# A change to a kernel

A Trainium2 kernel in raw Bass. Each change is traced through the code before it is run; then its result is given, and at the end why.

## The inputs

From the reference program:

~~~python
D_MODEL = 2048
BATCH = 1
SEQ = 256
DEPTH = 1
D_MIX = D_MODEL
HEAD_DIM = 128
ATT_HEADS = (D_MIX // 2) // HEAD_DIM
D_ATT = ATT_HEADS * HEAD_DIM
D_RNN = D_MIX - D_ATT
RNN_BLOCKS = 8
RNN_BLOCK = D_RNN // RNN_BLOCKS
CONV_WIDTH = 4
LRU_C = 8.0
Q_BLOCK = 128
COL_Q = 0
COL_K = COL_Q + D_ATT
COL_V = COL_K + D_ATT
COL_F = COL_V + D_ATT
COL_RX = COL_F + ATT_HEADS
COL_RG = COL_RX + D_RNN
D_IN_PROJ = COL_RG + D_RNN
N_GROUPS = 4
EXPERTS_PER_GROUP = 8
N_EXPERTS = N_GROUPS * EXPERTS_PER_GROUP
TOP_K_INNER = 2
D_EXPERT = D_MODEL // 8
D_PLE = 256
FORGET_BIAS_INIT = 2.0
EPS = 1e-6
N_HEADS_DIFF = 6
N_HEADS_MOBA = 4
N_HEADS_DIL = 6
N_SELF_HEADS = N_HEADS_DIFF + N_HEADS_MOBA + N_HEADS_DIL
W_DIFF = N_HEADS_DIFF * HEAD_DIM
W_MOBA = N_HEADS_MOBA * HEAD_DIM
W_DIL = N_HEADS_DIL * HEAD_DIM
MIX_WIDTH = W_DIFF + W_MOBA + W_DIL
DIFF_QK_DIM = HEAD_DIM // 2
MOBA_BLOCK = 256
MOBA_TOPK = 3
MOBA_Q_CHUNK = 64
DIL_PAIRS = ((128, 1), (512, 4), (2048, 16))
N_MEM = 256
def setup_inputs(seed=0):
    out = dict(first_inputs(seed))
    for name, value in second_inputs(seed + 1).items():
        if name != "x":
            out[name + "_2"] = value
    return out
def setup_inputs(seed=0):
    import zlib
    import numpy as np
    out = dict(_drawn_inputs(seed))
    spreads = {}
    factors = {'mix_norm': 3.053,
     'q_norm': 5.334,
     'k_norm': 5.74,
     'b_rec_gate': 8.0,
     'b_in_gate': 8.0,
     'ple_norm': 8.0,
     'g_mix_2': 3.879,
     'diff_lambda_2': 5.557,
     'diff_subln_2': 6.719,
     'g_cross_2': 8.0,
     'g_mem_2': 8.0,
     'g_ffn_2': 4.649,
     'conv_b_2': 31.081,
     'g_final_2': 7.756}
    for name, (base, spread) in spreads.items():
        noise = np.random.default_rng([zlib.crc32(name.encode()), seed]).standard_normal(out[name].shape)
        drawn = base * np.exp(spread * noise) if base else spread * noise
        out[name] = __import__('jax').numpy.asarray(drawn.astype(out[name].dtype))
    for name, factor in factors.items():
        out[name] = (out[name] * factor).astype(out[name].dtype)
    return out
~~~

## The kernel

This version passes the check below. Parts that the changes do not touch are left out, as marked.

~~~python
import math
from contextlib import ExitStack
import numpy as np
import concourse.bass as bass
from concourse import mybir
F32 = mybir.dt.float32
F32R = mybir.dt.float32r
BF16 = mybir.dt.bfloat16
I32 = mybir.dt.int32
ALU = mybir.AluOpType
ACT = mybir.ActivationFunctionType
AX_X = mybir.AxisListType.X
P = 128
# ... lines 14 to 17 left out
HEADS1 = 8
# ... lines 19 to 24 left out
N_SELF = N_DIFF + N_MOBA + N_DIL
# ... lines 26 to 63 left out
NORM2 = 8
# ... lines 65 to 73 left out
class Count:
# ... lines 75 to 81 left out
    def at(self, k=0, div=1, mul=1):
        v = (self.n + k) // div * mul
        if self.i is None:
            return v
        assert self.per % div == 0
        turn = self.per // div * mul
        return self.i * turn + (v - self.start * turn)
def program(nc, I, out):
    ctx = ExitStack()
    with ctx:
        def sb(name, shape, dt=F32):
            return ctx.enter_context(nc.sbuf_tensor(name, shape, dt))
        def sem(name):
            return ctx.enter_context(nc.semaphore(name))
        h = sb("h", [P, TT, D])
        vec = sb("vec", [P, N_VEC])
        ident = sb("ident", [P, P])
        mean = sb("mean", [P, P])
        eps = sb("eps", [P, 1])
        warm = sb("warm", [P, 1])
        lam = sb("lam", [P, 8])
        gain_q = sb("gain_q", [P, KT])
        ss = sb("ss", [P, TT])
        ss_parts = sb("ss_parts", [P, 2, TT])
        rms = sb("rms", [P, TT])
        rstd2 = sb("rstd2", [P, 2, TT])
# ... lines 108 to 114 stand in the diff
        size = (nc.sbuf_usable_end - base) // 32 * 32 - 64
        def at(name, kb, shape, dt=F32):
            off = int(kb * 1024)
            assert off + (2 if dt == BF16 else 4) * int(np.prod(shape[1:])) <= size, (name, off, shape, size)
            return nc.alloc_sbuf_tensor_at(name, shape, dt, offset=base + off)
        raw = at("raw", 0, [P, RING, CHUNK])
        wlo = at("wlo", 0, [P, RING, CHUNK], F32R)
        whi = at("whi", 32, [P, RING, CHUNK], F32R)
        mw = at("mw", 0, [P, 2 * RING, CHUNK])
        xhl = at("xhl", 64, [P, 2, KT, S], F32R)
        xh, xl = xhl[:, 0, :, :], xhl[:, 1, :, :]
        xg = at("xg", 64, [P, 2, KT, 2 * P])
        xT = at("xT", 64, [P, KT, S])
        junk_f = at("junk_f", 66, [P, TT, 1536])
# ... lines 129 to 135 left out
        qk1 = at("qk1", 0, [P, 16, S])
        sq1 = at("sq1", 16, [P, 16, S])
        v1 = at("v1", 16, [P, TT, 1024])
        rxp = at("rxp", 32, [P, RNN_T, 4 + S])
        a_t = at("a_t", 32, [P, RNN_T, S])
        rxc = at("rxc", 41, [P, RNN_T, S])
        gel = at("gel", 49, [P, RNN_T, S])
        r_t = at("r_t", 57, [P, RNN_T, S])
        i_t = at("i_t", 65, [P, RNN_T, S])
        w_rec = at("w_rec", 73, [P, RNN_T, P])
        w_ing = at("w_ing", 77, [P, RNN_T, P])
        negsel = at("negsel", 81, [P, HEADS1, P])
        causal = at("causal", 85, [P, S])
        c_cum = at("c_cum", 86, [P, S])
# ... lines 150 to 159 stand in the diff
        den = at("den", 76, [P, 2, 512])
        z_f = at("z_f", 69, [8, S])
        z_n = at("z_n", 70, [8, S])
        z_y = at("z_y", 71, [8, S])
        z_z = at("z_z", 72, [8, S])
        z_q = at("z_q", 57, [8, S])
        z_s = at("z_s", 58, [8, S])
        z_1 = at("z_1", 59, [8, S])
        t1 = [at("sneg1", 57, [P, 2, 512]), at("e1", 61, [P, 2, 512]), at("pt1", 65, [P, 2, 512])]
        rt_raw = at("rt_raw", 73, [P, KT * N_ROUTER + 92])
        rt_hi = at("rt_hi", 76, [P, KT * N_ROUTER + 92], F32R)
        rt_lo = at("rt_lo", 79, [P, KT * N_ROUTER + 92], F32R)
        lgT = at("lgT", 16, [P, S])
        lg = at("lg", 17, [P, TT, N_ROUTER])
# ... lines 174 to 221 left out
        bias = at("bias", 48, [P, N_SELF, S])
# ... lines 223 to 251 left out
        ps = [ctx.enter_context(nc.psum_tensor(f"ps{b}", [P, 512], F32)) for b in range(2)]
        wide_banks = dict(score=[acc[b][:, k * 512:(k + 1) * 512] for b in range(2) for k in range(2)], probs=tp, outs=ps)
        beside_blocks = dict(score=ps, probs=tp[0:1], outs=tp[1:2])
# ... lines 255 to 277 left out
        sq_ready, ms_mm, ms_root, qk_ready = sem("sq_ready"), sem("ms_mm"), sem("ms_root"), sem("qk_ready")
        inv_ready, inv_hi, inv_lo, inv_mm = (sem(n) for n in ("inv_ready", "inv_hi", "inv_lo", "inv_mm"))
# ... lines 280 to 456 left out
        def _(pool):
# ... lines 458 to 471 left out
            pool.dma_start(negsel[:, :, :], I["negsel"]).then_inc(late_in, 16)
# ... lines 473 to 478 left out
            pool.wait_ge(o_lo, HEADS1)
# ... lines 480 to 491 left out
            pool.dma_start(bias[:, :, :], diagonals).then_inc(b_in, 16)
            pool.wait_ge(o_mm, HEADS1 + 1)
# ... lines 494 to 501 left out
        M1 = HEADS1
# ... lines 503 to 516 left out
        AT = [dict(units=HEADS1, comps=[1] * HEADS1, causal=True, m0=0, u0=0, t=t1, held=2, **beside_blocks),
              dict(units=N_SELF, comps=comps2, causal=True, m0=M1, u0=HEADS1, t=t2, held=2, **beside_blocks),
              dict(units=N_MEM_HEADS, comps=[1] * N_MEM_HEADS, causal=False, m0=M1 + M2, u0=HEADS1 + N_SELF, t=t3, held=4,
                   score=[acc[1 - V_BANK][:, 0:512], acc[1 - V_BANK][:, 512:1024], ps[0], ps[1]], probs=tp, outs=ps)]
# ... lines 521 to 536 left out
        last_sum = [tp[0][:, :], tp[1][:, :], ps[0][:, :], ps[1][:, :], acc[1][:, 0:512], acc[1][:, 512:1024], ps[0][:, :], ps[1][:, :]]
        slots_tp = [tp[0], tp[1], ps[1]]
# ... lines 539 to 544 left out
        def _(pe):
# ... lines 546 to 548 left out
            def three(o, wh, wl, ah_, al_, first, last, weights_stationary):
# ... lines 550 to 552 left out
                for j, (w, a) in enumerate(pairs):
                    lhsT, rhs = (w, a) if weights_stationary else (a, w)
                    mm = pe.matmul(o, lhsT, rhs, start=first and j == 0, stop=last and j == 2, skip_group_check=True)
# ... lines 556 to 567 left out
            def both_terms(out, wh, wl, ahl, k, first, last, tiles):
                for ct in range(tiles):
                    pe.matmul(out(ct).rearrange("p (m n) -> p m n", m=2), wh[:, ct * P:ct * P + P], ahl[:, :, k, :], start=first,
                              stop=False, skip_group_check=True)
                for ct in range(tiles):
                    mm = pe.matmul(out(ct)[:, S:2 * S], wl[:, ct * P:ct * P + P], ahl[:, 0, k, :], start=False, stop=last,
                                   skip_group_check=True)
# ... lines 575 to 643 left out
            def spread_rows():
                pe.wait_ge(n_diag, spreads.n + 1)
                for t in range(TT):
                    mm = pe.matmul(ps[1][:, t * P:t * P + P], mean[:, :], diag[:, t, :], start=True, stop=True,
                                   skip_group_check=True)
                mm.then_inc(n_spread, 1)
                spreads.n += 1
            def run_in(count):
                for _ in range(count):
                    pe.matmul(ps[0][:, 0:P], mean[:, :], mean[:, :], start=True, stop=True, skip_group_check=True)
# ... lines 654 to 683 left out
            def scored(a, s, operands, scores_extra=None):
                A = AT[a]
                for c in range(A["comps"][s]):
# ... lines 687 to 692 left out
                    for t, (c0, c1, _) in enumerate(spans(A)):
                        w = c1 - c0
                        mm = pe.matmul(o[:, c0:c1], q[:, t * P:t * P + P], k[:, 0:w], start=True,
                                       stop=scores_extra is None, skip_group_check=True)
# ... lines 697 to 709 left out
            def valued(a, u, v):
# ... lines 711 to 717 left out
                if A["causal"]:
                    pe.matmul(o[:, 0:S], v(0), pt[:, 0:S], start=True, stop=False, skip_group_check=True)
                    mm = pe.matmul(o[:, P:S], v(1), pt[:, S:S + P], start=False, stop=True, skip_group_check=True)
                else:
                    pe.matmul(o[:, 0:S], v(0), pt[:, 0:S], start=True, stop=False, skip_group_check=True)
                    mm = pe.matmul(o[:, 0:S], v(1), pt[:, S:2 * S], start=False, stop=True, skip_group_check=True)
# ... lines 724 to 742 left out
            pe.matmul(ps[0][0:N_SELF, 0:384], tab[:, :], onehot[:, :], start=True, stop=True).then_inc(b_mm, 1)
# ... lines 744 to 748 left out
            for t in range(RNN_T):
                if t >= 2:
                    pe.wait_ge(gate_read, t - 1)
                pe.matmul(ps[t % 2][:, 0:S], w_rec[:, t, :], rxc[:, t, :], start=True, stop=True, skip_group_check=True)
                pe.matmul(ps[t % 2][:, S:2 * S], w_ing[:, t, :], rxc[:, t, :], start=True, stop=True,
                          skip_group_check=True).then_inc(gate_mm, 1)
            with pe.Fori(1, 4) as j:
                n.enter(j, 8, 1)
                bl.enter(j, 2, 1)
                features(xhl)
                n.leave(3)
                bl.leave(3)
            pe.wait_ge(f_split, 1)
            for k in range(KT):
                mm = three(tp[0][:, 0:S], f_hi[:, k * 8:k * 8 + P], f_lo[:, k * 8:k * 8 + P], xh[:, k, :], xl[:, k, :],
# ... lines 764 to 787 stand in the diff
                if c < 6:
                    qk_spread(c + 2)
            tokens(current, before=means)
            tokens(current, before=spreads_on)
            pe.wait_ge(c_ready, 1)
            pe.wait_ge(late_in, 48)
            def minus_c(u, o, w):
                return pe.matmul(o, negsel[:, u, :], c_cum[:, 0:w], start=False, stop=True, skip_group_check=True)
            rg_out, rg = [], Count()
            def rg_blocks(s, half):
                for _ in range(FILL1[s] - 1 if half else 1):
                    c = rg.n % 4
                    if c == 0:
                        rg_out.append(take())
                    feature_chunk(rg_out[-1], xhl, c)
                    rg.n += 1
            pe.wait_ge(qk_ready, 8)
            attend(0, lambda u, c: (qk1[:, u, :], qk1[:, HEADS1 + u, :]),
                   lambda u: lambda kt: v1[:, kt, u * P:u * P + P], minus_c, rg_blocks)
            def mix1(k):
                if k < HEADS1:
                    return o1[:, 0, k, :], o1[:, 1, k, :]
                return rnn_h[:, k - HEADS1, :], rnn_l[:, k - HEADS1, :]
            def mix1_ready(c):
                if c < HEADS1 // 2:
# ... lines 813 to 826 left out
            for k in range(KT):
# ... lines 828 to 830 left out
                mm = three(ps[0][:, 0:S], rt_hi[:, w], rt_lo[:, w], xh[:, k, :], xl[:, k, :], k == 0, k == KT - 1, True)
            mm.then_inc(rt_mm, 1)
            pe.wait_ge(rt_copy, 1)
            for t in range(TT):
                mm = pe.transpose(ps[1][:, t * P:t * P + P], lgT[:, t * P:t * P + P], ident[:, :])
# ... lines 836 to 842 left out
            pe.matmul(ps[0][:, 0:32], tri_b[:, :], taken[:, 0, :], start=True, stop=True, skip_group_check=True)
            pe.matmul(ps[0][:, 32:64], ones_b[:, :], taken[:, 0, :], start=True, stop=False, skip_group_check=True)
            pe.matmul(ps[0][:, 32:64], tri_b[:, :], taken[:, 1, :], start=False, stop=True, skip_group_check=True)
            pe.matmul(ps[0][:, 64:96], ones_b[:, :], taken[:, 0, :], start=True, stop=False, skip_group_check=True)
            pe.matmul(ps[0][:, 64:96], ones_b[:, :], taken[:, 1, :], start=False, stop=True,
                      skip_group_check=True).then_inc(rank_mm, 1)
# ... lines 849 to 858 left out
            def gather(q, k):
# ... lines 860 to 862 left out
                for j in range(2):
                    for m in range(2 * TT):
                        mm = pe.matmul(o[:, j * 2 * P:(j + 1) * 2 * P], x_k[m // TT][:, m % TT, 2 * k + j, :], g_quad[:, q % 2, m % TT, :],
                                       start=m == 0, stop=m == 2 * TT - 1, skip_group_check=True)
# ... lines 867 to 869 left out
            def scatter(g, k):
# ... lines 871 to 874 left out
                pe.matmul(o[:, :], GT[:, g % 2, q], yh[:, cs], start=True, stop=False, skip_group_check=True)
                pe.matmul(o[:, :], GT[:, g % 2, q], yl[:, cs], start=False, stop=True, skip_group_check=True).then_inc(t_done, 1)
            def transpose(g):
# ... lines 878 to 882 left out
                for t in range(TT):
                    mm = pe.matmul(o[:, S + t * P:S + (t + 1) * P], G[:, t, pair_cols(g)], ident_b[:, :], start=True,
                                   stop=True, skip_group_check=True)
                mm.then_inc(t_done, 1)
            def weights():
                o = use()
                for g in range(PAIRS):
                    for m in range(3 * TT):
                        mm = pe.matmul(o[:, 2 * g:2 * g + 2], G[:, m % TT, pair_cols(g)], c3[:, m // TT, m % TT, 2 * g:2 * g + 2],
                                       start=m == 0, stop=m == 3 * TT - 1, skip_group_check=True)
                mm.then_inc(t_done, 1)
            def gate_up(g, c):
# ... lines 895 to 902 left out
                for k in range(8):
                    for e in range(2):
                        r = slice(64 * e, 64 * e + 64)
                        x_e = xg[:, g // 2 % 2, c % 2 * 8 + k, g % 2 * P + 64 * e:g % 2 * P + 64 * e + 64]
                        mm = pe.matmul(ps[0][r, c // 2 * 256:c // 2 * 256 + 256], x_e,
                                       mw[:, s0 + 2 * e + k // 4, k % 4 * 256:(k % 4 + 1) * 256], start=c % 2 == 0 and k == 0,
                                       stop=c % 2 == 1 and k == 7, skip_group_check=True)
                mm.then_inc(w_used, 1)
            def down(g, j):
# ... lines 912 to 921 left out
                for c in range(2):
                    for b in range(2):
                        for e in range(2):
                            r = slice(64 * e, 64 * e + 64)
                            n5 = slice(b * 512, b * 512 + 512)
                            mm = pe.matmul(acc[c][r, n5], hid_t[:, j, r], mw[:, s0 + 2 * e + c, n5], start=j == 0, stop=j == 1,
                                           skip_group_check=True)
# ... lines 929 to 959 left out
            with pe.If(count > 0):
                pe.wait_ge(y_ready, 2 * PAIRS + 2)
                after_steps(pe)
                for k in range(KT // 2):
                    if k >= 2:
                        pe.wait_ge(ov_act, k - 1)
                    for j in range(2):
                        for t in range(TT):
                            pe.matmul(tp[k % 2][:, j * S + t * P:j * S + (t + 1) * P], x_hi[:, t, 2 * k + j, :], ident_r[:, :],
                                      start=True, stop=False, skip_group_check=True)
                            mm = pe.matmul(tp[k % 2][:, j * S + t * P:j * S + (t + 1) * P], x_lo[:, t, 2 * k + j, :], ident_r[:, :],
                                           start=False, stop=True, skip_group_check=True)
                    mm.then_inc(ov_pe, 1)
                pe.wait_ge(ov_act, KT // 2)
                with pe.Fori(0, count) as i:
                    for m in range(2):
                        pe.wait_ge(ov_in, i * 48 + (16 * m + 16))
                        for ht in range(2):
                            for k in range(KT):
                                mm = pe.matmul(ps[m][:, ht * S:(ht + 1) * S], ov_w[:, k, ht * P:(ht + 1) * P], xT[:, k, :],
                                               start=k == 0, stop=k == KT - 1, skip_group_check=True)
# ... lines 981 to 985 left out
                    for k in range(8):
                        if k >= 2:
                            pe.wait_ge(ov_dve, i * OV_DVE + k)
                        for m in range(2):
                            mm = pe.matmul(acc[0][:, k % 2 * 512:k % 2 * 512 + 512],
                                           hid_o[:, m * S + k % 2 * P:m * S + k % 2 * P + P],
                                           w2[:, m * D + k // 2 * 512:m * D + k // 2 * 512 + 512], start=m == 0, stop=m == 1,
                                           skip_group_check=True)
# ... lines 994 to 996 left out
            def last_scatter(k):
# ... lines 998 to 1002 left out
                pe.matmul(last_sum[k], GT[:, (PAIRS - 1) % 2, q], yh[:, cs], start=True, stop=False, skip_group_check=True)
                pe.matmul(last_sum[k], GT[:, (PAIRS - 1) % 2, q], yl[:, cs], start=False, stop=True,
                          skip_group_check=True).then_inc(last_done, 1)
# ... lines 1006 to 1027 left out
            def mixed_chunk(c):
# ... lines 1029 to 1032 left out
                else:
                    pe.wait_ge(o_lo, HEADS1 + 2 * c + 2)
# ... lines 1035 to 1040 left out
                        continue
                    b = bl.n - at2 - 1
                    if b < 0 or i == END2[b]:
                        out_2[:] = [take()]
                        b += 1
                    c = i - (END2[b - 1] if b else 0)
                    if BLOCKS2[b][0] == QK:
                        feature_chunk(out_2[0], xhl, c)
                    else:
                        token_chunk(out_2[0], current, c)
                    if n.n - n2 == END2[-1]:
                        out_2.clear()
            def projected(s, half):
                for blocks, u in ((SCORES2, s), (VALUES2, s - 2)):
                    if half == (blocks is VALUES2) and u in blocks:
# ... lines 1056 to 1062 stand in the diff
                    m = M1 + N_DIFF + s
                    pe.wait_ge(o_sq, 2 * g + 2)
                    pe.wait_ge(s_max, m)
                    pe.matmul(ps[(m + 1) % 2][:, :], mean[:, :], qk2[:, N_DIFF + 2 * g:N_DIFF + 2 * g + 2, :].rearrange("p a b -> p (a b)"),
                              start=True, stop=True, skip_group_check=True).then_inc(ms_mm, 1)
                projections(FILL2[s] // 2 if half else (FILL2[s] + 1) // 2)
            projections(FIRST2)
            attend(1, operands2, lambda u: lambda kt: v2[:, kt, V_TILE[u] * P:V_TILE[u] * P + P], None, beside_heads, projected)
            for c in (6, 7):
                mixed_chunk(c)
            pe.wait_ge(mem_in, 32)
            tokens(mixed, before=beside(mem, lambda g: None))
            tokens(mixed)
            def mem_rows(c):
                if c == 6:
# ... lines 1078 to 1109 left out
            tokens(heads3, 2, lambda c: pe.wait_ge(o_lo, HEADS1 + N_SELF + 2 * c + 2))
# ... lines 1111 to 1132 left out
        def _(act):
# ... lines 1134 to 1138 left out
            def split(k):
# ... lines 1140 to 1145 left out
                act.activation(whi[:, m % RING, :], raw[:, m % RING, :], ACT.Copy).then_inc(hi_ready, 1)
# ... lines 1147 to 1150 left out
            def own(ins):
                ins.then_inc(act_step, 1)
                steps.n += 1
# ... lines 1154 to 1156 left out
            def norm_rows(src, junk):
# ... lines 1158 to 1162 left out
                act.activation(rms[:, :], ss[:, :], ACT.Sqrt, bias=eps[:, 0:1], scale=1.0 / D).then_inc(n_rms, 1)
            def early_rows(junk):
                act.activation(junk, h[:, 0, 0:1536], ACT.Square, accum_out=ss_parts[:, 0, 0:1]).then_inc(n_early, 1)
            def late_rows(junk):
# ... lines 1167 to 1170 left out
                act.activation(rms[:, :], ss[:, :], ACT.Sqrt, bias=eps[:, 0:1], scale=1.0 / D).then_inc(n_rms, 1)
            def norm_part(hi, g):
                k = norms.n
                act.wait_ge(n_tp, 8 * k + g + 1)
                for j in range(2):
                    kt = 2 * g + j
                    o = act.activation(hi[:, kt, :], tp[g % 2][:, j * S:(j + 1) * S], ACT.Copy,
# ... lines 1178 to 1192 left out
            def exps(a, s):
                A = AT[a]
                sneg, e, _ = A["t"]
                for c in range(A["comps"][s]):
# ... lines 1197 to 1201 left out
                    for t, (c0, c1, _) in enumerate(spans(A)):
                        o = act.activation(dst[:, c0:c1], sneg[:, m % 2, c0:c1], ACT.Exp,
                                           bias=stat[:, m % 2, t:t + 1], scale=-1.0,
                                           accum_out=stat[:, m % 2, 2 + t:3 + t])
                    o.then_inc(s_exp, 1)
            def copied(a, u):
# ... lines 1208 to 1213 left out
                act.activation(pt[:, u % A["held"], 0:w], bank(A, "probs", u)[:, 0:w], ACT.Copy).then_inc(pt_copy, 1)
# ... lines 1215 to 1227 left out
            act.activation(warm[:, :], eps[:, :], ACT.Copy)
# ... lines 1229 to 1234 left out
                    split(g // 2 + 1)
                elif g == 7:
                    consume(1)
            norm_parts(xh, first_splits)
            consume(3)
            for i in range(4):
                act.wait_ge(x_in[i], 32)
            norm_rows(h, hs[:, 0, :])
            consume(4)
            consume(8)
            bl.n += 4
            act.wait_ge(lam_y, 1)
            act.activation(lru_t[:, 1, :], lru_t[:, 0, :], ACT.Exp, scale=-1.0).then_inc(lam_e, 1)
            act.wait_ge(lam_dot, 2)
# ... lines 1249 to 1255 stand in the diff
                act.activation(r_t[:, t, :], ps[t % 2][:, 0:S], ACT.Sigmoid, bias=col(V_BREC + t))
                act.activation(i_t[:, t, :], ps[t % 2][:, S:2 * S], ACT.Sigmoid, bias=col(V_BIN + t)).then_inc(gate_read, 1)
            def decay(b):
                two_t = slice(2 * b, 2 * b + 2)
                act.wait_ge(la_ready, b + 1)
                act.activation(a_t[:, two_t, :], r_t[:, two_t, :], ACT.Exp, scale=-1.0)
                act.activation(r_t[:, two_t, :], r_t[:, two_t, :], ACT.Tanh).then_inc(a_ready, 1)
            def root(b):
                two_t = slice(2 * b, 2 * b + 2)
                act.wait_ge(lru_q, b + 1)
                act.activation(r_t[:, two_t, :], r_t[:, two_t, :], ACT.Sqrt).then_inc(lru_root, 1)
            def squares(b):
                for c in range(2):
                    act.wait_ge(acc_free[bl.n % 2], bl.n // 2 + 1)
                    bl.n += 1
                act.activation(sq1[:, 4 * b:4 * b + 4, :], qk1[:, 4 * b:4 * b + 4, :], ACT.Square).then_inc(sq_ready, 1)
# ... lines 1272 to 1275 left out
            consume(4)
            root(0)
            decay(1)
            consume(4)
            squares(1)
            root(1)
            consume(4)
            decay(2)
            consume(4)
            squares(2)
            root(2)
            decay(3)
            consume(4)
            root(3)
            squares(3)
# ... lines 1291 to 1301 stand in the diff
                act.wait_ge(o_mm, u + 1)
                act.activation(o1[:, 0, u, :], bank(AT[0], "outs", u)[:, 0:S], ACT.Copy).then_inc(o_hi, 1)
            def gelu(tiles, blocks):
                for _ in range(blocks):
                    act.wait_ge(acc_free[bl.n % 2], bl.n // 2 + 1)
                    bl.n += 1
                act.activation(gel[:, tiles, :], gel[:, tiles, :], ACT.Gelu_apprx_tanh).then_inc(gel_ready, 1)
            def rg_blocks(s, half):
                consume(FILL1[s] - 1 if half else 1)
                if half and s == HEADS1:
                    gelu(slice(0, 6), 3)
            attend(0, out1, rg_blocks)
            act.wait_ge(rnn_ready, 1)
            act.activation(rnn_h[:, 0:6, :], gel[:, 0:6, :], ACT.Copy).then_inc(rnn_hi, 1)
            gelu(slice(6, 8), 1)
            act.wait_ge(rnn_ready, 2)
            act.activation(rnn_h[:, 6:8, :], gel[:, 6:8, :], ACT.Copy).then_inc(rnn_hi, 1)
# ... lines 1319 to 1321 left out
            act.activation(rt_hi[:, :], rt_raw[:, :], ACT.Copy).then_inc(rt_e, 1)
            consume(8)
            act.wait_ge(p_in, 16)
            act.activation(pT_h[:, :, :], pT[:, :, :], ACT.Copy).then_inc(rt_e, 1)
# ... lines 1326 to 1331 left out
            act.activation(warm[:, :], eps[:, :], ACT.Sqrt)
# ... lines 1333 to 1339 left out
            act.activation(lgT[:, :], ps[0][:, 0:S], ACT.Copy).then_inc(rt_copy, 1)
            def embedded(b):
                act.wait_ge(chunk_used, n.n + 1)
                act.activation(upb[:, :, b * 512:(b + 1) * 512], acc[bl.n % 2][:, :].rearrange("p (t n) -> p t n", t=TT),
                               ACT.Copy).then_inc(acc_free[bl.n % 2], 1)
# ... lines 1345 to 1347 left out
            for t in range(TT):
                act.activation(x_hi[:, t, :, :], h[:, t, :].rearrange("p (q k) -> p k q", k=KT), ACT.Copy,
# ... lines 1350 to 1358 left out
            def quad_slots(q):
                act.activation(g_quad[:, q % 2, :, :], G[:, :, q * 2 * P:(q + 1) * 2 * P], ACT.Copy).then_inc(quad_ready, 1)
            def gathered(q, k):
                act.wait_ge(t_done, tu.n + 1)
                b = tu.n % 3
                for j in range(2):
                    o = act.activation(xg[:, q % 2, 2 * k + j, :], slots_tp[b][:, j * 2 * P:(j + 1) * 2 * P], ACT.Copy,
# ... lines 1366 to 1368 left out
            def evict(g):
                act.wait_ge(w_ready, 1)
                act.wait_ge(w_used, STEPS * (g + 1))
                for b in range(2):
                    act.activation(yh[:, b * 1024:(b + 1) * 1024], acc[b][:, :], ACT.Copy,
                                   scale=w_slot[:, g:g + 1]).then_inc(y_hi, 1)
            def transposed(g):
                b = tu.n % 3
                act.wait_ge(t_done, tu.n + 1)
                act.activation(hid_t[:, :, :].rearrange("p a b -> p (a b)"), slots_tp[b][:, 0:S], ACT.Copy).then_inc(hid_lo, 1)
                act.activation(GT[:, g % 2, :], slots_tp[b][:, S:2 * S], ACT.Copy).then_inc(t_read[b], 1)
# ... lines 1380 to 1393 left out
            for g in range(PAIRS):
# ... lines 1395 to 1401 left out
                act.activation(sg[:, g % 2, :], ps[0][:, 0:256], ACT.Silu).then_inc(silu_ready, 1)
# ... lines 1403 to 1409 left out
            def evict_last():
                for k in range(4):
# ... lines 1412 to 1415 left out
                    act.activation(yh[:, k * 512:(k + 1) * 512], acc[k // 2][:, k % 2 * 512:k % 2 * 512 + 512], ACT.Copy,
# ... lines 1417 to 1423 left out
            with act.If(count > 0):
                after_steps(act)
                for k in range(KT // 2):
                    act.wait_ge(ov_pe, k + 1)
                    for j in range(2):
                        o = act.activation(xT[:, 2 * k + j, :], tp[k % 2][:, j * S:(j + 1) * S], ACT.Copy,
                                           scale=gain_q[:, 2 * k + j:2 * k + j + 1])
                    o.then_inc(ov_act, 1)
                with act.Fori(0, count) as i:
                    act.wait_ge(ov_pe, i * OV_PE + (OV_X + 1))
                    act.activation(sg.rearrange("p a b -> p (a b)"), ps[0][:, :], ACT.Silu).then_inc(ov_act, 1)
# ... lines 1435 to 1458 left out
            norms.n += 1
            h_done()
            norm_rows(h, hs[:, 0, :])
            consume(6)
            bl.n += 20
            def out2(u):
                q, k = tiles2(u)
                act.wait_ge(o_mm, HEADS1 + u + 1)
                if u < N_DIFF:
                    act.wait_ge(o_lo, HEADS1 + u + 1)
                    act.activation(qk2[:, k, :], qk2[:, q, :], ACT.Square).then_inc(o_sq, 1)
                else:
                    act.activation(qkr[:, k, :], bank(AT[1], "outs", u)[:, 0:S], ACT.Copy).then_inc(o_hi, 1)
            def beside_heads(s, half):
# ... lines 1473 to 1479 stand in the diff
                    act.wait_ge(qk_ready, 8 + g)
                    act.activation(qkr[:, N_DIFF + 2 * g - 2:N_DIFF + 2 * g, :], qk2[:, 2 * g - 2:2 * g, :], ACT.Copy).then_inc(rnn_hi, 1)
                consume(FILL2[s] // 2 if half else (FILL2[s] + 1) // 2)
            consume(FIRST2)
            attend(1, out2, beside=beside_heads)
            consume(2)
            norm_parts(xh, lambda g: consume(1))
            act.wait_ge(mem_in, 32)
            norm_rows(mem, junk_a[:, :])
            consume(16)
            bl.n += 4
            norm_parts(hh_, lambda g: consume(1))
            h_done()
            norm_rows(h, junk_c[:, 0, :])
            consume(8)
            bl.n += 5
            def out3(u):
                act.wait_ge(o_mm, HEADS1 + N_SELF + u + 1)
                act.activation(hh_[:, u, :], bank(AT[2], "outs", u)[:, 0:S], ACT.Copy).then_inc(o_hi, 1)
# ... lines 1499 to 1513 left out
            def hidden2(dst, first=False):
# ... lines 1515 to 1527 left out
                act.activation(dst, af[:, :, :], ACT.Copy).then_inc(a_hi, 1)
# ... lines 1529 to 1542 left out
            for b in range(4):
                if b < 3:
                    consume(FF_T // 2)
                else:
# ... lines 1547 to 1549 left out
                    act.activation(warm[:, :], eps[:, :], ACT.Sqrt)
# ... lines 1551 to 1556 left out
            act.activation(h[:, 1, 0:1536], h[:, 1, 0:1536], ACT.Copy,
                           scale=rstd2[:, (rows.n - 1) % 2, 1:2]).then_inc(fin_scaled, 1)
        @block.vector
        def _(dve):
# ... lines 1561 to 1565 left out
            def split(k):
# ... lines 1567 to 1570 left out
                dve.tensor_tensor(wlo[:, m % RING, :], raw[:, m % RING, :], whi[:, m % RING, :],
                                  ALU.subtract).then_inc(lo_ready, 1)
# ... lines 1573 to 1576 left out
            def own(ins):
                ins.then_inc(dve_step, 1)
                steps.n += 1
            def mine():
                dve.wait_ge(dve_step, steps.at())
# ... lines 1582 to 1584 left out
            def norm_rows(src, junk, spread=True):
# ... lines 1586 to 1590 left out
                dve.reciprocal(rstd2[:, k % 2, :], rms[:, :]).then_inc(n_inv, 1)
# ... lines 1592 to 1600 left out
            def late_rows(junk, early):
# ... lines 1602 to 1610 left out
                dve.reciprocal(rstd2[:, k % 2, :], rms[:, :]).then_inc(n_inv, 1)
            def take_rows():
                spreads.n += 1
                dve.wait_ge(n_spread, spreads.n)
                own(dve.tensor_scalar(rowR[:, :], ps[1][:, 0:S], float(P), None, ALU.mult))
# ... lines 1616 to 1632 left out
            def norm_part(hi, lo, g):
                k = norms.n
                dve.wait_ge(n_hi, 8 * k + g + 1)
                for j in range(2):
                    kt = 2 * g + j
                    o = dve.scalar_tensor_tensor(lo[:, kt, :], tp[g % 2][:, j * S:(j + 1) * S],
                                                 col(V_GAIN + k * KT + kt), hi[:, kt, :], ALU.mult, ALU.subtract)
# ... lines 1640 to 1658 left out
            def log1p(y, z, q, s, r):
                own(dve.tensor_scalar(z, y, 2.0, None, ALU.add))
                mine()
                own(dve.reciprocal(z, z))
# ... lines 1663 to 1707 left out
            def finish(A, u, f, e, sneg):
# ... lines 1709 to 1711 left out
                for c in range(2 if two_c else 1):
                    own(dve.reciprocal(rsum[:, (m + c) % 2, :], stat[:, (m + c) % 2, 2:4]))
                mine()
                if two_c:
                    own(dve.tensor_scalar(rsum[:, (m + 1) % 2, :], rsum[:, (m + 1) % 2, :], lam[:, 5:6], None, ALU.mult))
                for t, (c0, c1, _) in enumerate(spans(A)):
                    d = e[:, u % A["held"], c0:c1]
                    o = dve.tensor_scalar(d, d, rsum[:, m % 2, t:t + 1], None, ALU.mult)
                    if two_c:
                        own(o)
                if two_c:
                    mine()
                    for t, (c0, c1, _) in enumerate(spans(A)):
                        d = e[:, u % A["held"], c0:c1]
                        o = dve.scalar_tensor_tensor(d, sneg[:, (m + 1) % 2, c0:c1], rsum[:, (m + 1) % 2, t:t + 1], d,
                                                     ALU.mult, ALU.add)
                o.then_inc(p_ready, 1)
            own(dve.memset(eps[:, :], EPS))
# ... lines 1730 to 1738 stand in the diff
                if g == 1:
                    split(0)
                    split(1)
                elif g in (3, 5):
                    split(g // 2 + 1)
                elif g == 7:
                    consume(1)
            norm_parts(xh, xl, first_splits)
            consume(3)
            for i in range(4):
                dve.wait_ge(x_in[i], 32)
            dve.wait_ge(ident_in, 16)
            norm_rows(h, hs[:, 1, :])
            consume(4)
# ... lines 1753 to 1779 left out
            dve.scalar_tensor_tensor(frev[:, :], ps[0][0:N_SELF, 0:384], iscale[:, 0:1], addend[:, :],
# ... lines 1781 to 1796 left out
            own(dve.tensor_tensor(lam[:, 4:5], lam[:, 2:3], lam[:, 3:4], ALU.subtract))
# ... lines 1798 to 1802 left out
            dve.tensor_tensor(f_lo[:, :], f_raw[:, :], f_hi[:, :], ALU.subtract).then_inc(f_split, 1)
# ... lines 1804 to 1810 left out
            def one_less(b):
# ... lines 1812 to 1817 left out
                own(dve.reciprocal(d, d))
# ... lines 1819 to 1854 left out
            scan(3)
            def values(b):
                dve.wait_ge(chunk_used, n.n)
                dve.tensor_tensor(v1[:, :, b * 512:(b + 1) * 512], acc[bl.n % 2][:, :].rearrange("p (t n) -> p t n", t=TT),
                                  by_token(0, 512), ALU.mult).then_inc(acc_free[bl.n % 2], 1)
                bl.n += 1
            consume(4)
            dve.wait_ge(f_done, 1)
            own(dve.tensor_tensor(z_f[:, :], tp[0][0:8, 0:S], rowR[0:8, :], ALU.mult))
            mine()
            own(dve.tensor_scalar(z_f[:, :], z_f[:, :], vec[0:8, V_BF:V_BF + 1], None, ALU.add))
            mine()
            own(dve.tensor_scalar(z_n[:, :], z_f[:, :], -1.0, None, ALU.mult))
            mine()
# ... lines 1869 to 1883 stand in the diff
                dve.wait_ge(inv_mm, i + 1)
                two_h = qk1[:, 2 * g:2 * g + 2, :].rearrange("p a b -> p (a b)")
                dve.scalar_tensor_tensor(two_h, two_h, qg[:, 0:1] if g < 4 else col(V_KN), ps[i % 2][:, :],
                                         ALU.mult, ALU.mult).then_inc(qk_ready, 1)
                if i == 2:
                    n.n -= 1
                    values(0)
                    n.n += 1
            consume(2)
            values(1)
            def out1(u):
                dve.wait_ge(o_hi, u + 1)
                dve.tensor_tensor(o1[:, 1, u, :], bank(AT[0], "outs", u)[:, 0:S], o1[:, 0, u, :], ALU.subtract).then_inc(o_lo, 1)
            def gated(tiles, part):
# ... lines 1898 to 1900 left out
            def low(tiles, part):
                dve.wait_ge(rnn_hi, part)
                dve.tensor_tensor(rnn_l[:, tiles, :], gel[:, tiles, :], rnn_h[:, tiles, :], ALU.subtract).then_inc(rnn_lo, 1)
# ... lines 1904 to 1919 left out
            for b in range(4):
# ... lines 1921 to 1928 left out
                if b == 1:
                    dve.wait_ge(rt_e, 1)
                    dve.tensor_tensor(rt_lo[:, :], rt_raw[:, :], rt_hi[:, :], ALU.subtract).then_inc(rt_split, 1)
                if b == 2:
                    dve.wait_ge(rt_e, 2)
                    dve.tensor_tensor(pT_l[:, :, :], pT[:, :, :], pT_h[:, :, :], ALU.subtract).then_inc(pT_ready, 1)
# ... lines 1935 to 1947 left out
            lg_ps = ps[1][:, 0:S].rearrange("p (t n) -> p t n", t=TT)[:, :, 0:N_ROUTER]
# ... lines 1949 to 1965 left out
            dve.tensor_tensor(g_sh[:, :, :], gl, per(0, [P, TT, N_GROUPS]), ALU.subtract).then_inc(rt_read, 1)
# ... lines 1967 to 1980 left out
            dve.tensor_tensor(r_s[:, 6, :], r_s[:, 4, :], r_s[:, 2, :], ALU.subtract).then_inc(rt_read, 1)
# ... lines 1982 to 1990 left out
            def low_rows(t):
                dve.wait_ge(xh_ready, t + 1)
                dve.scalar_tensor_tensor(x_lo[:, t, :, :], h[:, t, :].rearrange("p (q k) -> p k q", k=KT), rstd2[:, 1, t:t + 1],
                                         x_hi[:, t, :, :], ALU.mult, ALU.subtract).then_inc(xl_ready, 1)
            low_rows(0)
            dve.wait_ge(rank_mm, 1)
            rank = ps[0][:, 0:64].rearrange("p (t e) -> p t e", t=TT)
# ... lines 1998 to 2011 left out
            own(dve.reciprocal(r_s[:, 10, :], r_s[:, 9, :]))
# ... lines 2013 to 2020 left out
            own(dve.tensor_copy(over[:, 0, :], ps[0][:, 64:96]))
# ... lines 2022 to 2025 left out
            own(dve.tensor_tensor(c_rest[:, :, :], comb[:, :, :], c3[:, 0, :, :], ALU.subtract))
# ... lines 2027 to 2029 left out
            own(dve.tensor_tensor(c3[:, 2, :, :], c_rest[:, :, :], c3[:, 1, :, :], ALU.subtract))
# ... lines 2031 to 2073 left out
            def evict(g):
                for b in range(2):
                    dve.wait_ge(y_hi, 2 * g + b + 1)
                    cs = slice(b * 1024, (b + 1) * 1024)
                    dve.scalar_tensor_tensor(yl[:, cs], acc[b][:, :], w_slot[:, g:g + 1], yh[:, cs], ALU.mult,
                                             ALU.subtract).then_inc(y_ready, 1)
# ... lines 2080 to 2086 left out
            for g in range(PAIRS):
# ... lines 2088 to 2092 left out
                dve.tensor_tensor(hid[:, g % 2, :], sg[:, g % 2, :], ps[0][:, 256:512], ALU.mult).then_inc(hid_ready, 1)
# ... lines 2094 to 2098 left out
            def evict_last():
                for k in range(4):
                    dve.wait_ge(y_hi, 2 * (PAIRS - 1) + k + 1)
                    cs = slice(k * 512, (k + 1) * 512)
                    dve.scalar_tensor_tensor(yl[:, cs], acc[k // 2][:, k % 2 * 512:k % 2 * 512 + 512], w_slot[:, PAIRS - 1:PAIRS],
                                             yh[:, cs], ALU.mult, ALU.subtract).then_inc(y_ready, 1)
# ... lines 2105 to 2110 left out
            with dve.If(count > 0):
                after_steps(dve)
                with dve.Fori(0, count) as i:
# ... lines 2114 to 2116 left out
                    dve.tensor_tensor(hid.rearrange("p a b -> p (a b)"), sg.rearrange("p a b -> p (a b)"), ps[1][:, :],
# ... lines 2118 to 2187 left out
                                  by_token(3, 512), ALU.mult).then_inc(acc_free[bl.n % 2], 1)
                bl.n += 1
            def projections(count):
                for _ in range(count):
                    consume(1)
                    if ev.n < len(BLOCKS2) and n.n - n2 >= END2[ev.n] + LAG2:
                        projected()
            def out2(u):
                q, k = tiles2(u)
                o = bank(AT[1], "outs", u)[:, 0:S]
                if u < N_DIFF:
                    dve.wait_ge(o_mm, HEADS1 + u + 1)
                    dve.tensor_copy(qk2[:, q, :], o).then_inc(o_lo, 1)
                else:
# ... lines 2202 to 2208 stand in the diff
                two_h = qk2[:, 2 * g:2 * g + 2, :].rearrange("p a b -> p (a b)")
                dve.scalar_tensor_tensor(two_h, two_h, qg[:, 1:2], root, ALU.mult, ALU.mult).then_inc(qk_ready, 1)
            def normed_low(g):
                dve.wait_ge(rnn_hi, 2 + g + 1)
                dve.tensor_tensor(qkr[:, 2 * g:2 * g + 2, :], qk2[:, 2 * g:2 * g + 2, :], qkr[:, N_DIFF + 2 * g:N_DIFF + 2 * g + 2, :],
                                  ALU.subtract).then_inc(rnn_lo, 1)
            def beside_heads(s):
                g = s - NORM2
                projections((FILL2[s] + 1) // 2)
                if 0 <= g < N_DIFF // 2:
                    normed(g)
                if 1 <= g <= N_DIFF // 2:
                    normed_low(g - 1)
                projections(FILL2[s] // 2)
# ... lines 2223 to 2226 left out
            attend(1, lambda u: bias[:, u, :], lambda u: DIFF_SCALE if u < N_DIFF else HEAD_SCALE, out2, beside_heads, True)
# ... lines 2228 to 2263 left out
            def out3(u):
                dve.wait_ge(o_hi, HEADS1 + N_SELF - N_DIFF + u + 1)
                dve.tensor_tensor(hl_[:, u, :], bank(AT[2], "outs", u)[:, 0:S], hh_[:, u, :], ALU.subtract).then_inc(o_lo, 1)
# ... lines 2267 to 2279 left out
            def hidden2(t0, hi, lo, first=False):
# ... lines 2281 to 2318 left out
                dve.tensor_tensor(lo, af[:, :, :], hi, ALU.subtract).then_inc(a_lo, 1)
# ... lines 2320 to 2366 left out
def _constants():
# ... lines 2368 to 2372 left out
    neg = np.zeros((P, HEADS1, P), np.float32)
    for u in range(HEADS1):
        neg[u, u, :] = -1.0
    c["negsel"] = neg
# ... lines 2377 to 2397 left out
def kernel(**inputs):
# ... lines 2399 to 2407 left out
    forget[:HEADS1, 0] = a["b_forget"][0]
# ... lines 2409 to 2414 left out
    arrays["w_f"] = rows(a["w_in"][0][:, COL_F:COL_F + HEADS1])
# ... lines 2416 to 2426 left out
~~~

## The check

Each version is built for the chip and then run in the instruction-level simulator with its race detector on. The run must end, and the outputs must be finite and agree with the reference within bounds. A version can fail by a data race, a semaphore race, a deadlock, NaN or inf, wrong values, a read of memory that it has not written, or a refusal by the build. The simulator fills memory that was never written with NaN and refuses most reads of bytes that still belong to an earlier tile. The race detector takes semaphore waits and drains, with what follows from them, as order. Queue order serves between TensorE's matmuls and transposes, except in the row-tile case below; on another engine it does not order a compute instruction's write after an earlier compute instruction's read, whatever the distance. It also counts as data races, when nothing orders them, two engines on one PSUM bank and 32-partition quadrant, reads included; two matmuls from different row tiles of one tiling mode into one bank and quadrant; and two Pool instructions in which different Q7 cores both read or both write the same 16 partitions, the cores being counted from each operand's start partition. A wait on an engine's compute instruction covers its earlier compute instructions. Most reads of SBUF or PSUM bytes last written under another tensor's name are refused, padding included.

## Change 1, to the kernel above

~~~diff
--- before.py
+++ after.py
@@ -108,7 +108,6 @@
         sp8 = sb("sp8", [P, RNN_T])
         lru_t = sb("lru_t", [P, 6, RNN_T])
         qg = sb("qg", [P, 2])
-        pick = sb("pick", [P, 16])
         stat = sb("stat", [P, 2, 4])
         rsum = sb("rsum", [P, 2, 2])
         base = (nc.sbuf_base + 31) // 32 * 32
@@ -150,10 +149,11 @@
         f_raw = at("f_raw", 87, [P, KT * 8 + 120])
         f_hi = at("f_hi", 88, [P, KT * 8 + 120], F32R)
         f_lo = at("f_lo", 89, [P, KT * 8 + 120], F32R)
-        turn = at("turn", 49, [8, HEADS1, P], F32R)
-        inv = at("inv", 53, [8, 512])
-        inv_l = at("inv_l", 53, [8, 512], F32R)
-        inv_h = at("inv_h", 55, [8, 512], F32R)
+        turn = at("turn", 49, [P, 4, P], F32R)
+        turn_f = at("turn_f", 49, [P, 4, P])
+        inv = at("inv", 51, [P, 2, 512])
+        inv_l = at("inv_l", 51, [P, 2, 512], F32R)
+        inv_h = at("inv_h", 24, [P, 2, 512], F32R)
         o1 = at("o1", 0, [P, 2, HEADS1, S], F32R)
         rnn_h = at("rnn_h", 32, [P, RNN_T, S], F32R)
         rnn_l = at("rnn_l", 49, [P, RNN_T, S], F32R)
@@ -764,24 +764,25 @@
                            k == 0, k == KT - 1, True)
             mm.then_inc(f_done, 1)
             pe.wait_ge(gate_read, RNN_T)
-            def qk_mean(g):
-                pe.wait_ge(sq_ready, g // 2 + 1)
-                mm = pe.matmul(ps[0][0:8, :], pick[:, 7 - g:15 - g], sq1[:, 2 * g:2 * g + 2, :].rearrange("p a b -> p (a b)"),
-                               start=g == 0, stop=g == 7, skip_group_check=True)
-                if g == 7:
-                    mm.then_inc(ms_mm, 1)
+            def qk_means(b):
+                pe.wait_ge(sq_ready, 2 * b + 2)
+                for j in range(4):
+                    g = 4 * b + j
+                    mm = pe.matmul(ps[b][32 * j:32 * j + 32, :], mean[:, 0:32], sq1[:, 2 * g:2 * g + 2, :].rearrange("p a b -> p (a b)"),
+                                   start=True, stop=True, skip_group_check=True)
+                mm.then_inc(ms_mm, 1)
             def qk_spread(i):
-                if i == 0:
-                    pe.wait_ge(inv_lo, 1)
+                if i < 2:
+                    pe.wait_ge(inv_lo, i + 1)
                 if i >= 2:
                     pe.wait_ge(qk_ready, i - 1)
                 g = QK_ORDER[i]
-                pe.matmul(ps[i % 2][:, :], turn[:, g, :], inv_h[:, :], start=True, stop=False, skip_group_check=True)
-                pe.matmul(ps[i % 2][:, :], turn[:, g, :], inv_l[:, :], start=False, stop=True,
+                pe.matmul(ps[i % 2][:, :], turn[:, g % 4, :], inv_h[:, g // 4, :], start=True, stop=False, skip_group_check=True)
+                pe.matmul(ps[i % 2][:, :], turn[:, g % 4, :], inv_l[:, g // 4, :], start=False, stop=True,
                           skip_group_check=True).then_inc(inv_mm, 1)
             def means(c):
-                for g in range(2 * c, 2 * c + 2) if c < 4 else ():
-                    qk_mean(g)
+                if c in (1, 3):
+                    qk_means(c // 2)
                 if c >= 6:
                     qk_spread(c - 6)
             def spreads_on(c):
@@ -1056,7 +1057,7 @@
                         i = at2 + blocks[u]
                         pe.wait_ge(acc_free[i % 2], i // 2 + 1)
                 if half == 0 and NORM2 < s <= NORM2 + N_DIFF // 2:
-                    pe.wait_ge(ms_root, 1 + s - NORM2)
+                    pe.wait_ge(ms_root, 2 + s - NORM2)
             def beside_heads(s, half):
                 g = s - NORM2
                 if half == 0 and 0 <= g < N_DIFF // 2:
@@ -1249,7 +1250,6 @@
             act.activation(lam[:, 2:4], lam[:, 0:2], ACT.Exp).then_inc(lam_e, 1)
             act.wait_ge(late_in, 48)
             act.activation(f_hi[:, :], f_raw[:, :], ACT.Copy).then_inc(f_z, 1)
-            act.activation(turn[:, :, :], negsel[0:8, :, :], ACT.Copy)
             consume(8)
             for t in range(RNN_T):
                 act.wait_ge(gate_mm, t + 1)
@@ -1291,11 +1291,13 @@
             consume(4)
             act.wait_ge(f_abs, 1)
             act.activation(z_y[:, :], z_n[:, :], ACT.Exp, scale=-1.0).then_inc(f_y, 1)
-            act.wait_ge(ms_mm, 1)
-            act.activation(inv[:, :], ps[0][0:8, :], ACT.Sqrt, bias=eps[0:8, 0:1]).then_inc(ms_root, 1)
+            for b in range(2):
+                act.wait_ge(ms_mm, b + 1)
+                act.activation(inv[:, b, :], ps[b][:, :], ACT.Sqrt, bias=eps[:, 0:1]).then_inc(ms_root, 1)
             consume(1)
-            act.wait_ge(inv_ready, 1)
-            act.activation(inv_h[:, :], inv[:, :], ACT.Copy).then_inc(inv_hi, 1)
+            for b in range(2):
+                act.wait_ge(inv_ready, b + 1)
+                act.activation(inv_h[:, b, :], inv[:, b, :], ACT.Copy).then_inc(inv_hi, 1)
             consume(11)
             bl.n += 2
             def out1(u):
@@ -1473,7 +1475,7 @@
                 g = s - NORM2
                 if half == 0 and 0 <= g < N_DIFF // 2:
                     m = M1 + N_DIFF + s
-                    act.wait_ge(ms_mm, 1 + g + 1)
+                    act.wait_ge(ms_mm, 2 + g + 1)
                     act.activation(qk2[:, N_DIFF + 2 * g:N_DIFF + 2 * g + 2, :].rearrange("p a b -> p (a b)"), ps[(m + 1) % 2][:, :],
                                    ACT.Sqrt, bias=eps[:, 0:1]).then_inc(ms_root, 1)
                 if half == 0 and 1 <= g <= N_DIFF // 2:
@@ -1730,9 +1732,6 @@
             own(dve.memset(mean[:, :], 1.0 / P))
             own(dve.memset(c_cum[:, :], 0.0))
             own(dve.memset(rxp[:, :, 0:4], 0.0))
-            own(dve.memset(pick[:, :], 0.0))
-            mine()
-            own(dve.memset(pick[:, 7:8], 1.0 / P))
             dve.memset(f_raw[:, KT * 8:], 0.0).then_inc(consts, 1)
             dve.wait_ge(vec_in, 16)
             def first_splits(g):
@@ -1869,15 +1868,21 @@
             dve.tensor_tensor(z_n[:, :], z_n[:, :], z_f[:, :], ALU.max).then_inc(f_abs, 1)
             dve.wait_ge(f_y, 1)
             own(dve.memset(z_1[:, :], 1.0))
+            own(dve.memset(turn_f[:, :, :], 0.0))
+            mine()
+            for j in range(4):
+                own(dve.memset(turn_f[32 * j:32 * j + 1, j, :], -1.0))
             log1p(z_y[:, :], z_z[:, :], z_q[:, :], z_s[:, :], z_n[:, :])
             own(dve.scalar_tensor_tensor(z_f[:, :], z_f[:, :], 0.0, z_n[:, :], ALU.min, ALU.subtract))
             mine()
             dve.tensor_tensor_scan(c_cum[0:8, :], z_1[:, :], z_f[:, :], 0.0, ALU.mult, ALU.add).then_inc(c_ready, 1)
-            dve.wait_ge(ms_root, 1)
-            dve.reciprocal(inv[:, :], inv[:, :]).then_inc(inv_ready, 1)
+            for b in range(2):
+                dve.wait_ge(ms_root, b + 1)
+                dve.reciprocal(inv[:, b, :], inv[:, b, :]).then_inc(inv_ready, 1)
             consume(1)
-            dve.wait_ge(inv_hi, 1)
-            dve.tensor_tensor(inv_l[:, :], inv[:, :], inv_h[:, :], ALU.subtract).then_inc(inv_lo, 1)
+            for b in range(2):
+                dve.wait_ge(inv_hi, b + 1)
+                dve.tensor_tensor(inv_l[:, b, :], inv[:, b, :], inv_h[:, b, :], ALU.subtract).then_inc(inv_lo, 1)
             consume(1)
             for i, g in enumerate(QK_ORDER):
                 consume(1)
@@ -2202,7 +2207,7 @@
                     dve.wait_ge(o_hi, HEADS1 + u - N_DIFF + 1)
                     dve.tensor_tensor(qkr[:, q, :], o, qkr[:, k, :], ALU.subtract).then_inc(o_lo, 1)
             def normed(g):
-                dve.wait_ge(ms_root, 1 + g + 1)
+                dve.wait_ge(ms_root, 2 + g + 1)
                 root = qk2[:, N_DIFF + 2 * g:N_DIFF + 2 * g + 2, :].rearrange("p a b -> p (a b)")
                 own(dve.reciprocal(root, root))
                 mine()
~~~

### Trace

1. Hunks in order.
- `pick` removed.
- `turn` becomes [P,4,P] F32R at 49, with the alias `turn_f` (F32) at 49. `inv`/`inv_l` become [P,2,512] at 51, `inv_h` [P,2,512] at 24.
- PE: `qk_means(b)` puts four matmuls into quadrants of `ps[b]`, `ms_mm` +1 per b. `qk_spread` waits `inv_lo` i+1 for i<2 and reads `turn[:, g%4]`, `inv_h/inv_l[:, g//4]`. `means` calls `qk_means` at c=1,3.
- PE second-layer wait on `ms_root` +1.
- ACT: the copy `negsel` to `turn` removed.
- ACT: Sqrt and hi copy looped over b; `ms_root`, `inv_hi` each count 2.
- ACT second-layer wait on `ms_mm` +1.
- DVE: `pick` memsets removed.
- DVE: memsets of `turn_f`; reciprocal and low part looped over b.
- DVE second-layer wait on `ms_root` +1.

2. Layout in KiB per partition. `turn` is 4×128×4 = 2048 bytes, 49 to 51. `inv` is 2×512×4 = 4096 bytes, 51 to 55. Both lie in `gel` (49 to 57), the range the old tensors used, now on 128 partitions. `inv_h` is 24 to 28. `sq1` spans 16 to 32 at 1 KiB per row, so `inv_h` covers rows 8 to 11, with b=0 on rows 8,9 (g=4) and b=1 on rows 10,11 (g=5). `v1` is 2×1024×4 = 8 KiB, 16 to 24, and ends where `inv_h` starts. All are below `f_lo` at 89, so the `size` assertion is not reached.

3. Does the write of `inv_h[:, 0, :]` overtake PE's read of `sq1` rows 8,9? That read is in `qk_means(1)` (g=4..7), whose last matmul raises `ms_mm` to 2. On ACT the first loop runs `wait_ge(ms_mm, 1)`, Sqrt, `wait_ge(ms_mm, 2)`, Sqrt, and only then the hi copies. The wait for 2 stands before both copies and covers PE's earlier matmuls. ACT's own earlier write `squares(2)` is ordered through `sq_ready` 4, `ms_mm` 2. Closed by `act.wait_ge(ms_mm, b + 1)` at b=1.

4. `qk_means` by hand. b=0 waits `sq_ready` 2: `squares(0)` and `squares(1)` give rows 0 to 7; g=0..3 reads rows 0 to 7. b=1 waits 4 and reads rows 8 to 15. Each output is `ps[b][32j:32j+32, :]`, 512 fp32 columns, one bank, lhsT `mean[:, 0:32]` with K=128 and M=32. The Trainium skill, "PSUM — Partial Sum Buffer", states that the start flag clears bits only on the written quadrants, and that column tiles may share a bank on disjoint partitions. Each matmul is a whole group in one row tile, start partitions 0, 32, 64, 96. All 128 partitions of both banks are written before the Sqrt reads them. `ps[1]` is a new target here; its gate reader is covered by `pe.wait_ge(gate_read, RNN_T)`. Any other user of `ps[1]` in this stretch is in lines left out.

5. PSUM reuse in `qk_spread`. i=0 writes `ps[0]` after `inv_lo` ≥ 1, which follows `inv_hi` 1, `inv_ready` 1, `ms_root` 1, the Sqrt of `ps[0]`. i=1 writes `ps[1]` after `inv_lo` ≥ 2, which follows `ms_root` 2. i=2 waits `qk_ready` 1, i=7 waits 6: DVE's read of the same bank two trips back. No bank is shared by two engines at once.

6. Does i=0 read only half 0 of `inv_h`/`inv_l`? It waits for `inv_lo` 1 only, but reads index `QK_ORDER[0] // 4`. If `QK_ORDER[0]` is 4 or more, the read of `inv_l[:, 1, :]` is unordered against DVE's second subtract. The definition of `QK_ORDER` is left out, so this stays undecided. From i=1 on both halves are covered.

7. Counts in the second layer. `ms_mm` and `ms_root` now stand at 2 after the first layer. For g=0, ACT waits `ms_mm` 3, DVE waits `ms_root` 3, and PE at s=NORM2+1=9 waits 2+1 = 3. For g=2 the values are 5, 5 and 5 at s=11. Each is met by exactly the intended increment. `inv_ready`, `inv_hi`, `inv_lo` have no later printed wait.

8. DVE neighbours. The zero memset of `turn_f` is followed by `mine()`, then four one-partition memsets at partitions 0, 32, 64, 96. `log1p` contains `mine()`, which covers them, and `inv_lo` carries them on to PE. The ordering of these writes against PE's read holds. The removed `pick` block took a `mine()` with it; the remaining memsets there write distinct tensors, and `consts` rides on the last one. `reciprocal(inv[:, b])` is ordered before the subtract by `inv_ready`, `inv_hi`.

9. Who writes `turn` under that name? Before the change it was `act.activation(turn[:, :, :], negsel[0:8, :, :], ACT.Copy)`. That line is removed. The only writes of bytes 49 to 51 KiB are now `dve.memset(turn_f[:, :, :], 0.0)` and `dve.memset(turn_f[32 * j:32 * j + 1, j, :], -1.0)`, through the tensor allocated as "turn_f". The first read is `pe.matmul(ps[0][:, :], turn[:, g % 4, :], inv_h[:, g // 4, :], ...)` in `qk_spread(0)`, through the tensor allocated as "turn". The other aliases in this block keep names straight: `inv_l` is written under its own name by the subtract before PE reads it, and `inv_h` by the ACT copy. `turn` has no such step in the printed code. The check refuses most reads of bytes last written under another tensor's name. The refusal comes at `means(6)`, on every schedule.

10. A build-time question stands beside it: `turn` is an F32R matmul operand whose producer is an F32 memset, and the F32R matmuls now have K=128 in place of 8. Whether the builder refuses an F32R operand that no F32R write produced, the Trainium skill does not say. No printed line decides it.

11. Values, briefly. `turn[:, j, :]` has −1 on partition 32j and zeros elsewhere, so the spread yields minus row 32j of `inv`, the inverse root for g = 4b+j. The old `turn` came from `negsel`, also −1. The sign applies to q and k alike and cancels in the scores. The zero rows multiply finite values, since every partition holds a real mean plus `eps`. The arithmetic is unchanged.

12. Weighing. Waits, counts, banks and arithmetic close in steps 3 to 5, 7, 8 and 11. Step 6 is a possible race that depends on an unprinted constant, and step 10 is a possible refusal without support in the printed lines. Step 9 is certain on every schedule, and it falls on the stationary operand of the very first spread matmul, no later than the race of step 6. The forecast is a refused read of `turn`, whose bytes were last written as `turn_f`.

Verdict before the run: it reads memory that it has not written, or goes out of bounds (chance of passing: 7 in 100).

### Result

The version read memory that it had not written, or went out of bounds.

~~~text
RuntimeError: Attempt to read data for sbuf tensor turn_79 (id: 53) accessed memory that's potentially conflicting with
  - turn_f_80 (line 118, 
~~~

## Trying a fix

Step 9 found this fault: the refused tensor `turn_79` is `turn`, and the conflicting `turn_f_80` is the name its memsets wrote; the message is cut after line 118. A repair must write `turn` under its own name, as the low part does for `inv_l` over `inv`.

~~~diff
--- before.py
+++ after.py
@@ -1873,4 +1873,6 @@
             for j in range(4):
                 own(dve.memset(turn_f[32 * j:32 * j + 1, j, :], -1.0))
+            mine()
+            own(dve.tensor_copy(turn[:, :, :], turn_f[:, :, :]))
             log1p(z_y[:, :], z_z[:, :], z_q[:, :], z_s[:, :], z_n[:, :])
             own(dve.scalar_tensor_tensor(z_f[:, :], z_f[:, :], 0.0, z_n[:, :], ALU.min, ALU.subtract))
~~~

The copy reads `turn_f` after `mine()` and writes all of `turn` as F32R in place. `inv_lo` then covers it for PE, and `own` keeps the DVE step count right. No space is added. What remains is what the stop hid: `QK_ORDER[0]` may select the second half, and unprinted lines may use 24 to 28 KiB. The in-place pattern already works for `inv_l`, so a pass is likely. Chance of passing: 82 in 100.

The patched version passed the check.

The run confirms that the refusal of `turn` is gone and that no hidden fault stopped the check; nothing was run on a chip. "A repair must write `turn` under its own name" is too strong: a read under the name `turn_f` would also match, though untried. The patch quiets the check: the same 0.0 and -1.0 are copied onto their own bytes. It adds one DVE copy and one wait, and keeps the whole change.

## Why change 1 failed

The rule that decides comes from the check's description: most reads count as written only if the last write of their bytes went through the same tensor name. Before the change `act.activation(turn[:, :, :], negsel[0:8, :, :], ACT.Copy)` satisfied it.

By the code only the checker objects: the memsets write 0.0 and -1.0 to the bytes that the matmul reads, and `mine()` in `log1p` followed by `inv_lo` orders them before TensorE. A chip run: not run.

The trace in hindsight. Step 9 decided it, by the real cause. One sentence in it is too wide: the memsets are the only printed writes of bytes 49 to 51 KiB between the zero memset of `turn_f` and the read of `turn`, not the only ones, since `gel` and `rnn_l` also start at 49 and are written later; the conclusion does not depend on it. Step 6 rested on the left-out `QK_ORDER`; the patch touches neither `qk_spread` nor `inv_lo`, and the race detector reported no race there in the passing run. Step 10 is settled for the builder: the failing version, with F32 memsets behind an F32R operand, built and reached the simulator. The patched version fills `turn` by an F32R copy and passed with K=128. Step 4 rested partly on left-out lines for other users of `ps[1]`; the patched version keeps the same banks and offsets and passed. The chip's behaviour on these points: not run.

To carry over. When a change removes the instruction that filled a tensor and adds a second allocation at the same offset to write it in another dtype, find the last write before the first read and compare the tensor names. A copy from the second allocation into the tensor that is read restores the name; the shared offset alone does not.
